# A change to a kernel

A Trainium2 kernel in raw Bass. Each change is traced through the code before it is run; then its result is given, and at the end why.

## The inputs

From the reference program:

~~~python
D_MODEL = 1024
BATCH = 1
SEQ = 256
DEPTH = 2
N_MIXERS = 2
WINDOWS = (128, 512, 2048)
DILATIONS = (1, 4, 16)
N_GROUPS = len(WINDOWS)
N_HEADS = 16
HEAD_DIM = D_MODEL // N_HEADS
ROPE_THETA = 10000.0
POOL_SIZES = (2, 4, 8, 16)
N_POOL_GROUPS = len(POOL_SIZES)
POOL_CH = D_MODEL // N_POOL_GROUPS
D_FF = ((8 * D_MODEL // 3 + 255) // 256) * 256
N_EXPERTS = 8
TOP_K = 2
D_FF_EXPERT = 7 * D_MODEL // 2
MOE_BLOCK = 256
RMS_EPS = 1e-6
MASK_VALUE = -1e30
kernel_name = 'hybrid_dilated_attn_pool_moe_trunk'
_drawn_inputs = setup_inputs
def setup_inputs(seed: int = 0) -> dict:
    key = jax.random.key(seed)
    ks = jax.random.split(key, 16)
    n_even = (DEPTH + 1) // 2
    n_odd = DEPTH // 2
    f32 = jnp.float32
    def nrm(k, shape, fan_in):
        return jax.random.normal(k, shape, f32) * (fan_in ** -0.5)
    def gain(k, shape):
        return 1.0 + 0.1 * jax.random.normal(k, shape, f32)
    return {
        'x': jax.random.normal(ks[0], (BATCH, SEQ, D_MODEL), f32),
        'mix_norm': gain(ks[1], (DEPTH, D_MODEL)),
        'ffn_norm': gain(ks[2], (DEPTH, D_MODEL)),
        'attn_w_qkv': nrm(ks[3], (n_even, D_MODEL, N_GROUPS * 3 * D_MODEL), D_MODEL),
        'attn_w_o': nrm(ks[4], (n_even, D_MODEL, D_MODEL), D_MODEL),
        'pool_w': nrm(ks[5], (n_odd, N_POOL_GROUPS, POOL_CH, POOL_CH), POOL_CH),
        'pool_scale': gain(ks[6], (n_odd, D_MODEL)),
        'dense_w_gate': nrm(ks[7], (n_even, D_MODEL, D_FF), D_MODEL),
        'dense_w_up': nrm(ks[8], (n_even, D_MODEL, D_FF), D_MODEL),
        'dense_w_down': nrm(ks[9], (n_even, D_FF, D_MODEL), D_FF),
        'moe_router': nrm(ks[10], (n_odd, D_MODEL, N_EXPERTS), D_MODEL),
        'moe_w_gate': nrm(ks[11], (n_odd, N_EXPERTS, D_MODEL, D_FF_EXPERT), D_MODEL),
        'moe_w_up': nrm(ks[12], (n_odd, N_EXPERTS, D_MODEL, D_FF_EXPERT), D_MODEL),
        'moe_w_down': nrm(ks[13], (n_odd, N_EXPERTS, D_FF_EXPERT, D_MODEL), D_FF_EXPERT),
        'final_norm': gain(ks[14], (D_MODEL,)),
    }
def setup_inputs(seed=0):
    import zlib
    import numpy as np
    out = dict(_drawn_inputs(seed))
    spreads = {}
    factors = {}
    for name, (base, spread) in spreads.items():
        noise = np.random.default_rng([zlib.crc32(name.encode()), seed]).standard_normal(out[name].shape)
        drawn = base * np.exp(spread * noise) if base else spread * noise
        out[name] = __import__('jax').numpy.asarray(drawn.astype(out[name].dtype))
    for name, factor in factors.items():
        out[name] = (out[name] * factor).astype(out[name].dtype)
    return out
~~~

## The kernel

This version passes the check below. Parts that the changes do not touch are left out, as marked.

~~~python
from contextlib import ExitStack
import concourse.bass as bass
from concourse import mybir
ALU = mybir.AluOpType
ACT = mybir.ActivationFunctionType
AX = mybir.AxisListType
F32 = mybir.dt.float32
F32R = mybir.dt.float32r
I32 = mybir.dt.int32
U32 = mybir.dt.uint32
P = 128
SEQ = 256
TT = SEQ // P
D = 1024
KD = D // P
GROUPS = 3
HEADS = 16
HD = 64
# ... lines 19 to 24 left out
E = 8
D_FFE = 3584
EB = 512
N_EB = D_FFE // EB
POOL_SIZES = (2, 4, 8, 16)
PG = len(POOL_SIZES)
# ... lines 31 to 34 left out
UNIT = 2048
RAW = 4
SPLIT = 3
N_QKV = QUARTERS * GROUPS * 3
U_WO = N_QKV
U_DENSE = U_WO + QUARTERS
U_POOL = U_DENSE + 3 * N_FB
U_MOE = U_POOL + 1
UE = 6 * N_EB
# ... lines 44 to 53 left out
for _b in range(N_EB):
# ... lines 55 to 57 left out
MOE_SEQ += [("down", N_EB - 1, 0), ("down", N_EB - 1, 1)]
# ... lines 59 to 66 left out
for _light in (True, False):
    _at = [_i for _i in range(1, E) if IS_WIDE[_i] != _light]
    for _n, _i in enumerate(_at):
# ... lines 70 to 118 left out
ORDER += [("scores", 12), ("piece", 0), ("piece", 1), ("piece", 2),
          ("split", U_WO + 2), ("turn", 12), ("scores", 13), ("piece", 3), ("turn out", 2),
          ("values", 12), ("piece", 4), ("split hi", U_WO + 3), ("turn", 13), ("scores", 14), ("piece", 5),
          ("split lo", U_WO + 3), ("values", 13), ("piece", 6), ("turn", 14), ("scores", 15), ("split hi", U_WO + 4),
          ("piece", 7), ("values", 14), ("piece", 8), ("turn", 15), ("part lo", 0), ("piece", 9), ("values", 15),
          ("turn out", 3), ("piece", 10), ("piece", 11), ("part lo", 1), ("piece", 12), ("piece", 13), ("piece", 14),
# ... lines 125 to 131 stand in the diff
    ctx = ExitStack()
    with ctx:
        def sb(name, shape, dt=F32, scope=ctx):
            return scope.enter_context(nc.sbuf_tensor(name, shape, dt))
        def sem(name):
            return ctx.enter_context(nc.semaphore(name))
# ... lines 138 to 146 left out
        x = sb("x", [P, TT, D])
        twin = ExitStack()
        hn = sb("hn", [P, TT, D], F32, twin)
        twin.close()
        hn_hi = sb("hn_hi", [P, TT, D], F32R)
        rows = sb("rows", [P, 2, D])
        gain_col = sb("gain_col", [P, 4, KD])
        ident = sb("ident", [P, P])
# ... lines 155 to 180 left out
        ssq = sb("ssq", [P, 3, 2, TT])
# ... lines 182 to 196 left out
        out_T = hn[:, :, :].rearrange("p t d -> p (t d)")
# ... lines 198 to 206 left out
        place = sb("place", [P, SEQ])
# ... lines 208 to 223 left out
        dh, dsg = (rows[:, 1, n * 512:(n + 1) * 512].rearrange("p (t n) -> p t n", t=TT) for n in range(2))
# ... lines 225 to 229 left out
        picked = rows[:, 0, :]
        y_rows = rows[:, 1, :]
        partial = rows[:, 1, 0:SEQ]
        pick_scaled = rows[:, 1, SEQ:SEQ + TT * WIDE].rearrange("p (t s) -> p t s", t=TT)
        hn_rows = nc.dram_tensor("hn_rows", (SEQ + P, D), F32, kind="Internal").ap()
        sums = nc.dram_tensor("sums", (SEQ + P, D), F32, kind="Internal").ap()
# ... lines 236 to 241 left out
        ps = [ctx.enter_context(nc.psum_tensor(f"bank{n}", [P, 512], F32)) for n in range(8)]
# ... lines 243 to 283 left out
        place_tr, place_ready = sem("place_tr"), sem("place_ready")
        y_scaled, y_right_scaled = sem("y_scaled"), sem("y_right_scaled")
        scattered, sums_back, x_summed, x_again = sem("scattered"), sem("sums_back"), sem("x_summed"), sem("x_again")
        scatter_done, rows_back, info_hi_ready = sem("scatter_done"), sem("rows_back"), sem("info_hi_ready")
        final_gain_landed = sem("final_gain_landed")
# ... lines 289 to 295 stand in the diff
            return units[u].rearrange("p (k n) -> p k n", k=2)
        def expert_source(j, e):
            return expert_units[j, bass.ds(e, 1)].rearrange("a p (k n) -> (a p) k n", k=2)
        ring = [extra[:, n, :] for n in range(2)]
        ring += [raw_more[:, n, :] for n in range(3)]
# ... lines 301 to 307 left out
        ring.append(hn[:, :, :].rearrange("p t d -> p (t d)"))
# ... lines 309 to 344 left out
        def rstd(m, t):
            return stat[:, m, 6 + t:7 + t]
        def halves(u, at, n):
            return w_hi[:, u % SPLIT, at:at + n], w_lo[:, u % SPLIT, at:at + n]
        def product(bank, hi, lo, w, start, stop):
            nc.tensor.matmul(bank, hi, w[0], start=start, stop=False)
            nc.tensor.matmul(bank, hi, w[1], start=False, stop=False)
            return nc.tensor.matmul(bank, lo, w[0], start=False, stop=stop)
        def output_of(c):
            if c < ASIDE:
                return aside[:, 2 * c, :], aside[:, 2 * c + 1, :]
            cols = slice(c * 512, (c + 1) * 512)
            return a_hi[:, cols], a_lo[:, cols]
# ... lines 358 to 361 left out
        def _(sp):
            def load(src, home):
                where, landed, _value = home
                sp.dma_start(where.rearrange("p (k n) -> p k n", k=src.shape[1]), src).then_inc(landed, 16)
            for q in range(4):
                part = slice(q * KD * SEQ // 4, (q + 1) * KD * SEQ // 4)
                sp.dma_start(xT[:, part], xT_in[:, part]).then_inc(xT_landed[q], 16)
                part = slice(q * UNIT // 4, (q + 1) * UNIT // 4)
                sp.dma_start(raw[:, 0, part], units[0][:, part]).then_inc(unit0_landed[q] if q < 3 else raw_landed[0], 16)
            def load_halves(u):
                for half, landed in ((0, first_half_landed[u - 1]), (1, raw_landed[u])):
                    part = slice(half * UNIT // 2, (half + 1) * UNIT // 2)
                    sp.dma_start(raw[:, u, part], units[u][:, part]).then_inc(landed, 16)
            load_halves(1)
            sp.dma_start(ident[:, :], ident_in).then_inc(ident_landed, 16)
            sp.dma_start(x[:, :, :], x_in.rearrange("(t p) d -> p t d", p=P)).then_inc(x_landed, 16)
            load_halves(2)
            for dst, src in ((cos[:, :], cos_in), (sin[:, :], sin_in)):
                sp.dma_start(dst, src).then_inc(tables_landed, 16)
            load(unit_source(3), home(3))
            sp.dma_start(mask[:, :, :], mask_in.rearrange("t p d -> p t d")).then_inc(mask_landed, 16)
            for dst, src in ((iota[:, :], iota_in),
                             (token_f32[:, :, :], token_in.rearrange("(t p) c -> p t c", p=P)),
                             (rows[:, 0, :], pool_scale[0:1, :].to_broadcast([P, D]))):
                sp.dma_start(dst, src).then_inc(consts_landed, 16)
            ahead = {30 + 4 * n: n for n in range(2)}
            ahead.update({U_DENSE + 4 + 3 * n: 2 + n for n in range(8)})
            for u in range(RAW, U_MOE):
                if u == 2 * RAW:
                    sp.wait_ge(tie_ready, MEMSETS)
                    for table, at in ((hn_rows, EMPTY), (sums, 0), (sums, P), (sums, EMPTY)):
                        for n in range(2):
                            sp.dma_start(table[at:at + P, n * EB:(n + 1) * EB], sg[:, :]).then_inc(empty_stored, 16)
                sp.wait_ge(lo_ready, u - RAW + 1)
                load(unit_source(u), home(u))
                if u in ahead:
                    n = ahead[u]
                    if n == 2:
                        sp.wait_ge(o_ready, N_STEP)
                    elif n == 5:
                        sp.wait_ge(unit_used, U_WO + ASIDE)
# ... lines 403 to 410 left out
            for n in range(len(ahead), MAIN):
                i, j = divmod(n, UE)
                if i and j == 0:
                    if i == 1:
                        sp.wait_ge(order_ready, 1)
                    e = sp.value_load(order_i[0:1, i:i + 1], min_val=0, max_val=E - 1)
                if n in released:
                    sp.wait_ge(*released[n])
                elif FREED[n] is not None:
                    sp.wait_ge(unit_used, U_MOE + FREED[n] + 1)
                load(expert_source(j, e), expert_home(i, j))
            def load_final_gain():
                sp.dma_start(rows[:, 0, :], final_norm.rearrange("(a n) -> a n", a=1).to_broadcast([P, D]))\
                    .then_inc(final_gain_landed, 16)
            sp.wait_ge(picked_tr, E - 1)
            load_final_gain()
            sp.wait_ge(routed, 1)
            more = sp.value_load(over_i[0:1, 0:1], min_val=0, max_val=1)
            def store_output():
                for n in range(2):
                    cols = slice(n * 512, (n + 1) * 512)
                    sp.wait_ge(hn_ready, TT + n + 1)
                    sp.dma_start(out[0:P, cols], hn[:, 0, cols]).then_inc(out_stored, 16)
                sp.wait_ge(out_stored, 16 * 2 * TT)
# ... lines 435 to 441 stand in the diff
                    with sp.Fori(0, E) as e:
                        i = e + E * (r + 1)
                        for j in range(UE):
                            sp.wait_ge(unit_used, U_MOE + i * UE + j - AGAIN + 1)
                            load(expert_source(j, e), expert_home(i, j))
                sp.wait_ge(scatter_done, E * (ROUNDS + 1))
                sp.dma_start(x[:, :, :], sums[0:SEQ, :].rearrange("(t p) d -> p t d", p=P)).then_inc(x_again, 16)
# ... lines 449 to 451 left out
        def _(pool):
# ... lines 453 to 459 left out
            for n in range(N_QKV * 2 // 3):
                pool.wait_ge(rope_read, n + 1)
                c, g, part = n // (2 * GROUPS), n // 2 % GROUPS, n % 2
                if c >= 2:
                    pool.wait_ge(scores_ready, 4 * (c - 1))
                nc.gpsimd.tensor_tensor(qkT[:, c % 2, part, g].rearrange("p a t -> p (a t)"), roped[:, n % 2],
                                        rot[:, n % 2], ALU.add).then_inc(rope_ready, 1)
# ... lines 467 to 476 left out
            pool.dma_start(hn_rows[0:SEQ, :].rearrange("(t p) d -> p t d", p=P), hn[:, :, :]).then_inc(rows_stored, 16)
# ... lines 478 to 488 left out
            def scatter(i, parity, wide, total):
                pool.wait_ge(y_scaled, i + 1)
                nc.gpsimd.indirect_dma_start(sums_halves[:, :], bass.IndirectOffsetOnAxis(ap=spots[:, parity, 0:1], axis=0),
                                             y_rows[:, 0:512], None, compute_op=ALU.add).then_inc(scattered, 16)
                if wide:
                    nc.gpsimd.indirect_dma_start(sums_parts[:, :], bass.IndirectOffsetOnAxis(ap=spots[:, parity, 1:2], axis=0),
                                                 y_rows[:, 512:768], None, compute_op=ALU.add).then_inc(scattered, 16)
# ... lines 496 to 503 left out
            pool.dma_start(hn[:, :, :], sums[0:SEQ, :].rearrange("(t p) d -> p t d", p=P)).then_inc(sums_back, 16)
# ... lines 505 to 516 left out
        def _(act):
# ... lines 518 to 520 left out
            def squares(m):
                nc.scalar.activation(hn[:, 0, :], x[:, 0, :], ACT.Square, accum_out=stat[:, m, 0:1]).then_inc(ss_ready, 1)
# ... lines 523 to 525 left out
            def split_turned(m, k):
                src = ps[4 + k // 2][:, k % 2 * SEQ:(k % 2 + 1) * SEQ]
                dst = a_hi[:, k * SEQ:(k + 1) * SEQ]
                nc.scalar.activation(dst, src, ACT.Copy, scale=gain_col[:, m, k:k + 1]).then_inc(a_hi_ready, 1)
# ... lines 530 to 537 left out
            for q in range(4):
                act.wait_ge(xT_landed[q], 16)
                for k in (2 * q, 2 * q + 1):
                    c = slice(k * SEQ, (k + 1) * SEQ)
                    nc.scalar.activation(a_hi[:, c], xT[:, c], ACT.Copy, scale=gain_col[:, 0, k:k + 1]).then_inc(a_hi_ready, 1)
# ... lines 543 to 560 left out
            for kind, n in ORDER:
# ... lines 562 to 581 left out
                elif kind == "scores":
                    for side in range(2):
# ... lines 584 to 588 left out
                        nc.scalar.activation(e_sb[:, side, :], s_sb[:, side, :], ACT.Exp, scale=SCALE,
                                             bias=softs[:, n % 2, 1, side:side + 1],
                                             accum_out=softs[:, n % 2, 2, side:side + 1]).then_inc(exp_ready, 1)
# ... lines 592 to 610 left out
            for s, (kind, b) in enumerate(DENSE_SEQ):
                if s and DENSE_SEQ[s - 1][0] == "second":
# ... lines 613 to 616 left out
                    for t in range(TT):
                        last = nc.scalar.activation(dsg[:, t, :], dense_bank(d, t)[:, 0:FB], ACT.Silu, scale=rstd(1, t))
# ... lines 619 to 630 left out
            junk = (sg[:, :], h[:, :], rows[:, 0, 0:512], rows[:, 0, 512:D])
            def square(m, t, n, q):
                nc.scalar.activation(junk[q], x[:, t, n * 512:(n + 1) * 512], ACT.Square, scale=D ** -0.5,
                                     accum_out=ssq[:, m - 2, n, t:t + 1]).then_inc(ssq_ready, 1)
            def split_token(n, t):
                cols = slice(n * 512, (n + 1) * 512)
                nc.scalar.activation(token_hi[:, t, cols], x[:, t, cols], ACT.Copy, scale=rstd(2, t)).then_inc(pool_hi_ready, 1)
# ... lines 638 to 657 left out
            for k in range(KD):
                if k % 2 == 0:
                    act.wait_ge(tr_ready, 4 + k // 2 + 1)
                nc.scalar.activation(a_hi[:, k * SEQ:(k + 1) * SEQ], window_bank(k), ACT.Copy,
                                     scale=gain_col[:, 2, k:k + 1]).then_inc(a_hi_ready, 1)
# ... lines 663 to 679 left out
            for t in range(TT):
                nc.scalar.activation(hn[:, t, :], x[:, t, :], ACT.Copy, scale=rstd(3, t)).then_inc(hn_ready, 1)
            load_table(ACT.Exp, 3)
            def softmax_exp():
                act.wait_ge(shifted_ready, 1)
                for t in range(TT):
                    nc.scalar.activation(route[:, t, 2, :], route[:, t, 1, :], ACT.Exp, scale=rstd(3, t)).then_inc(weights_exp, 1)
            def silu(i, b, wide):
                n = WIDE * 4 if wide else NEAR * 4
                if not isinstance(i, int) or i or b:
                    act.wait_ge(h_ready, i * N_EB + b)
                nc.scalar.activation(sg[:, 0:n], ps[2 + b % 2][:, 0:n], ACT.Silu).then_inc(silu_ready, 1)
            def hidden_near(i, b, wide):
                act.wait_ge(htr_ready, i * N_EB + b + 1)
# ... lines 694 to 698 left out
            def results(i, parity, wide):
# ... lines 700 to 703 left out
                last = nc.scalar.activation(y_rows[:, 0:512], ps[0][:, :], ACT.Copy, scale=slot_gate[:, parity, 0:1])
                if wide:
                    last = nc.scalar.activation(y_rows[:, 512:768], ps[1][:, 0:256], ACT.Copy, scale=slot_gate[:, parity, 1:2])
                last.then_inc(y_scaled, 1)
            def expert(i, parity, wide, last):
                for j, (kind, b, half) in enumerate(MOE_SEQ):
# ... lines 710 to 712 left out
                    if half == 1 and (kind == "gate" and b or kind == "down" and b == N_EB - 2):
                        hidden_near(i, b - 1 if kind == "gate" else b + 1, wide)
                    if last and (kind, b, half) == ("up", 2, 1):
                        act.wait_ge(place_tr, 1)
# ... lines 717 to 728 stand in the diff
                for n in range(2):
                    cols = slice(n * 512, (n + 1) * 512)
                    act.wait_ge(weighted_ready, n + 1)
                    nc.scalar.activation(hn[:, 1, cols], hn[:, 1, cols], ACT.Copy, scale=rstd(4, 1)).then_inc(out_ready, 1)
                    act.wait_ge(out_ready, n + 1)
                    act.dma_start(out[P:SEQ, cols], hn[:, 1, cols]).then_inc(out_stored, 16)
            softmax_exp()
            for k in range(0, KD, 2):
                act.wait_ge(gather_ready, k + 1)
                nc.scalar.activation(xg[:, k, :], first_bank(k), ACT.Copy, scale=gain_col[:, 3, k:k + 1])\
# ... lines 739 to 745 left out
            act.wait_ge(unit_used, U_MOE + MAIN)
            act.wait_ge(spots_ready, E)
            act.wait_ge(scatter_done, E - 1)
            nc.scalar.activation(y_rows[:, 0:256], ps[0][:, 0:256], ACT.Copy, scale=slot_gate[:, (E - 1) % 2, 0:1])\
# ... lines 750 to 763 stand in the diff
            def squares(m):
                nc.vector.tensor_tensor_reduce(out=hn[:, 1, :], in0=x[:, 1, :], in1=x[:, 1, :], scale=1.0, scalar=0.0,
                                               op0=ALU.mult, op1=ALU.add, accum_out=stat[:, m, 1:2])\
                    .then_inc(ss1_ready, 1)
            def mean(m):
                dve.wait_ge(ss1_ready, m + 1)
                dve.wait_ge(ss_ready, m + 1)
                nc.vector.tensor_scalar(stat[:, m, 2:2 + TT], stat[:, m, 0:TT], 1.0 / D, EPS, ALU.mult, ALU.add)\
# ... lines 772 to 776 left out
            def split_turned(m, before_these, tiles):
                for k in tiles:
                    if k % 2 == 0:
                        dve.wait_ge(a_hi_ready, before_these + k + 2)
                    cols = slice(k * SEQ, (k + 1) * SEQ)
                    nc.vector.scalar_tensor_tensor(a_lo[:, cols], ps[4 + k // 2][:, k % 2 * SEQ:(k % 2 + 1) * SEQ],
                                                   gain_col[:, m, k:k + 1], a_hi[:, cols].bitcast(F32),
                                                   ALU.mult, ALU.subtract).then_inc(a_lo_ready, 1)
            def part_lo(half):
                dve.wait_ge(hi_ready, U_DENSE + 1)
                c = slice(half * UNIT // 2, (half + 1) * UNIT // 2)
                part = nc.vector.tensor_tensor(w_lo[:, U_DENSE % SPLIT, c], home(U_DENSE)[0][:, c],
                                               w_hi[:, U_DENSE % SPLIT, c].bitcast(F32), ALU.subtract)
                if half:
                    part.then_inc(lo_ready, 1)
# ... lines 792 to 795 left out
            def add_piece(q):
# ... lines 797 to 801 left out
                cols = x[:, t, n * 512:(n + 1) * 512]
                nc.vector.tensor_tensor(cols, cols, ps[q % 2][:, :], ALU.add).then_inc(wo_added, 1)
            dve.wait_ge(gains_landed, 16)
            for q in range(4):
                for k in (2 * q, 2 * q + 1):
                    dve.wait_ge(a_hi_ready, k + 1)
                    c = slice(k * SEQ, (k + 1) * SEQ)
                    nc.vector.scalar_tensor_tensor(a_lo[:, c], xT[:, c], gain_col[:, 0, k:k + 1], a_hi[:, c].bitcast(F32),
                                                   ALU.mult, ALU.subtract).then_inc(a_lo_ready, 1)
# ... lines 811 to 832 left out
            for t in range(TT):
                nc.vector.tensor_scalar(diag[:, t, :], ident[:, :], rstd(0, t), None, ALU.mult).then_inc(diag_ready, 1)
# ... lines 835 to 838 left out
            for table in (cos, sin):
                nc.vector.tensor_tensor(table[:, :], table[:, :], ps[3][:, 0:SEQ], ALU.mult).then_inc(turns_ready, 1)
            split_lo(dve, 3)
            behind = None
            for kind, n in ORDER:
# ... lines 844 to 846 left out
                if kind == "unit":
                    if not is_v(n):
# ... lines 849 to 854 left out
                        bank = unit_bank(n)[:, :].rearrange("p (a t) -> p a t", a=2)
                        straight = roped[:, q % 2].rearrange("p (a t) -> p a t", a=2)
                        turned = rot[:, q % 2].rearrange("p (a t) -> p a t", a=2)
                        nc.vector.tensor_tensor(straight, bank, cos[:, :].unsqueeze(1).to_broadcast([P, 2, SEQ]), ALU.mult)
# ... lines 859 to 869 left out
                elif kind == "scores":
# ... lines 871 to 874 left out
                    for side in range(2):
# ... lines 876 to 879 left out
                        nc.vector.tensor_tensor_reduce(out=s_sb[:, side, :], in0=ps[3 + side][:, 0:SEEN], in1=mask[:, t, :],
                                                       scale=1.0, scalar=-3e38, op0=ALU.add, op1=ALU.max,
                                                       accum_out=softs[:, n % 2, 0, side:side + 1])\
                            .then_inc(masked_ready, 1)
                        dve.wait_ge(masked_ready, 2 * n + side + 1)
                        nc.vector.tensor_scalar(softs[:, n % 2, 1, side:side + 1], softs[:, n % 2, 0, side:side + 1],
                                                -SCALE, None, ALU.mult).then_inc(bias_ready, 1)
# ... lines 887 to 915 left out
            for s, (kind, b) in enumerate(DENSE_SEQ):
# ... lines 917 to 938 left out
                for g in {5: (0,), 4: (1,), 3: (2, 3)}.get(len(DENSE_SEQ) - s, ()):
# ... lines 940 to 942 left out
                    part = where[:, g * 512:(g + 1) * 512].rearrange("p (k n) -> p k n", k=2)
                    scale = rows[:, 0, g * 256:(g + 1) * 256].unsqueeze(1).to_broadcast([P, 2, D // PG])
                    nc.vector.tensor_tensor(part, part, scale, ALU.mult).then_inc(pool_w_scaled, 1)
# ... lines 946 to 953 left out
            def add_down(t, n):
# ... lines 955 to 958 left out
                cols = x[:, t, n * 512:(n + 1) * 512]
                nc.vector.tensor_tensor(cols, cols, ps[2 * t + n][:, :], ALU.add).then_inc(ffn_added, 1)
            def mean_of_tile(t):
                dve.wait_ge(ssq_ready, 2 * (t + 1))
                nc.vector.scalar_tensor_tensor(stat[:, 2, 2 + t:3 + t], ssq[:, 0, 0, t:t + 1], EPS, ssq[:, 0, 1, t:t + 1],
                                               ALU.add, ALU.add).then_inc(var_ready, 1)
# ... lines 965 to 968 left out
            def split_token(n, t, q):
                dve.wait_ge(pool_hi_ready, q + 1)
                cols = slice(n * 512, (n + 1) * 512)
                nc.vector.scalar_tensor_tensor(token_lo[:, t, cols], x[:, t, cols], rstd(2, t),
                                               token_hi[:, t, cols].bitcast(F32),
                                               ALU.mult, ALU.subtract).then_inc(pool_lo_ready, 1)
            def turned_lo(k):
                if k % 2 == 0:
                    dve.wait_ge(a_hi_ready, 2 * KD + QUARTERS + k + 2)
                cols = slice(k * SEQ, (k + 1) * SEQ)
                nc.vector.scalar_tensor_tensor(a_lo[:, cols], window_bank(k), gain_col[:, 2, k:k + 1], a_hi[:, cols].bitcast(F32),
                                               ALU.mult, ALU.subtract).then_inc(a_lo_ready, 1)
            def add_pooled(g, t):
# ... lines 982 to 985 left out
                cols = x[:, t, g * 256:(g + 1) * 256]
                nc.vector.scalar_tensor_tensor(cols, pool_bank(g, t), inv_count[:, t, g:g + 1], cols,
                                               ALU.mult, ALU.add).then_inc(pool_added, 1)
# ... lines 989 to 1015 left out
            dve.wait_ge(ssq_ready, 8)
# ... lines 1017 to 1059 left out
            def slots_known(i, parity, wide):
# ... lines 1061 to 1065 left out
                for part in range(2 if wide else 1):
                    at = SEQ + 4 * part
                    nc.vector.tensor_scalar(spots[:, parity, part:part + 1], ps[7][:, at:at + 1], float(2 * part + 2),
                                            token_f32[:, part, 1:2], ALU.mult, ALU.add)
                    last = nc.vector.tensor_reduce(slot_gate[:, parity, part:part + 1], ps[7][:, at + 1:at + 3], AX.X, ALU.add)
                last.then_inc(spots_ready, 1)
            def picked_tokens(i, wide):
                dve.wait_ge(picked_tr, i)
                gain = gain_col[:, 3, :]
                last = nc.vector.tensor_tensor(near_of(xg), ps[3][:, :].rearrange("p (c s t) -> p c s t", c=4, s=2),
                                               gain.rearrange("p (s c) -> p c s", s=2).unsqueeze(3).to_broadcast([P, 4, 2, NEAR]),
                                               ALU.mult)
                if wide:
                    last = nc.vector.tensor_tensor(far_of(xg), ps[5][:, 0:256].rearrange("p (c s t) -> p c s t", c=2, s=4),
                                                   gain.rearrange("p (s c) -> p c s", s=4).unsqueeze(3).to_broadcast([P, 2, 4, FAR]),
                                                   ALU.mult)
                last.then_inc(xg_ready, 1)
            def hidden(i, b, wide):
                n = WIDE * 4 if wide else NEAR * 4
                dve.wait_ge(silu_ready, i * N_EB + b + 1)
                if not isinstance(i, int) or i or b:
                    dve.wait_ge(htr_ready, i * N_EB + b)
                nc.vector.tensor_tensor(h[:, 0:n], sg[:, 0:n], ps[4 + b % 2][:, 0:n], ALU.mult).then_inc(h_ready, 1)
            def hidden_far(i, b, wide):
                dve.wait_ge(hT_near_ready, i * N_EB + b + 1)
# ... lines 1091 to 1096 left out
            def expert(i, wide, after):
                for j, (kind, b, half) in enumerate(MOE_SEQ):
# ... lines 1099 to 1101 left out
                    if half == 1 and (kind == "gate" and b or kind == "down" and b == N_EB - 2):
                        hidden_far(i, b - 1 if kind == "gate" else b + 1, wide)
                    after(kind, b, half)
            def after_unit(i):
                def after(kind, b, half):
# ... lines 1107 to 1111 left out
                    if i == E - 1:
                        if (kind, b, half) == ("gate", 4, 0):
                            dve.wait_ge(sums_back, 16)
                            for t in range(TT):
                                nc.vector.tensor_tensor(x[:, t, :], x[:, t, :], hn[:, t, :], ALU.add).then_inc(x_summed, 1)
# ... lines 1117 to 1121 left out
                    if (kind, b, half) == ("down", N_EB - 2, 0):
# ... lines 1123 to 1126 left out
            def by_position():
# ... lines 1128 to 1136 left out
                chain(nc.vector.tensor_reduce(light[:, 0, 1:E], square(1), AX.X, ALU.add))
                chain(nc.vector.tensor_tensor(square(0), light[:, 0, 1:E].unsqueeze(1).to_broadcast([P, n, n]),
                                              token_f32[:, 0, 3:2 + E].unsqueeze(2).to_broadcast([P, n, n]), ALU.is_equal))
                chain(nc.vector.tensor_tensor(square(1), square(0), iota[:, 0:n].unsqueeze(1).to_broadcast([P, n, n]), ALU.mult))
                chain(nc.vector.tensor_reduce(order_f[:, 1:E], square(1), AX.X, ALU.add))
                nc.vector.tensor_copy(order_i[:, 1:E], order_f[:, 1:E]).then_inc(order_ready, 1)
                for dst, natural in ((slot_at, slot1), (gate_at, gate_w)):
                    for t in range(TT):
                        nc.vector.tensor_tensor(square(1 + t), square(0), natural[:, t, 1:E].unsqueeze(1).to_broadcast([P, n, n]),
                                                ALU.mult).then_inc(route_step, 1)
                        steps[0] += 1
                    dve.wait_ge(route_step, steps[0])
                    for t in range(TT):
                        last = nc.vector.tensor_reduce(dst[:, t, 1:E], square(1 + t), AX.X, ALU.add)
                    chain(last)
                chain(nc.vector.tensor_scalar(light[:, 1, 1:E], light[:, 0, 1:E], float(N_LIGHT), float(FAR), ALU.is_lt, ALU.mult))
                nc.vector.tensor_scalar(beyond[:, :, 0], slot1[:, :, 0], -float(WIDE), None, ALU.add)
                for t in range(TT):
                    last = nc.vector.scalar_tensor_tensor(beyond[:, t, 1:E], slot1[:, t, 1:E], -float(WIDE), light[:, 1, 1:E],
                                                          ALU.add, ALU.add)
                chain(last)
                chain(nc.vector.tensor_scalar(far, beyond[:, :, :], 0.0, None, ALU.is_gt))
                nc.vector.tensor_reduce(over[:, 0:1], far, AX.XY, ALU.add).then_inc(over_ready, 1)
            infos = [0]
            def slot_table():
                infos[0] += 1
                nc.vector.tensor_copy(slot_info[:, :, :, 1], gate_at[:, :, :]).then_inc(info_hi_ready, 1)
                for c in (0, 3):
                    nc.vector.tensor_tensor(slot_info[:, :, :, c], token_f32[:, :, 0:1].to_broadcast([P, TT, E]),
                                            slot_at[:, :, :], ALU.subtract).then_inc(token_ready, 1)
# ... lines 1167 to 1187 stand in the diff
                                        ALU.is_equal, ALU.mult).then_inc(scaled_ready, 1)
            dve.wait_ge(counted, 1)
            nc.vector.tensor_copy(cnt[:, :], ps[1][:, TT * E:(TT + 1) * E]).then_inc(counts_read, 1)
            nc.vector.tensor_copy(slot_at[:, :, 0], slot1[:, :, 0])
            softmax_weights()
            for k in range(1, KD, 2):
                dve.wait_ge(gather_ready, k + 1)
                nc.vector.tensor_scalar(xg[:, k, :], first_bank(k), gain_col[:, 3, k:k + 1], None, ALU.mult)\
# ... lines 1196 to 1202 left out
            dve.wait_ge(routed, 1)
            more = dve.value_load(over_i[0:1, 0:1], min_val=0, max_val=1)
            expert(E - 1, IS_WIDE[E - 1], after_unit(E - 1))
            dve.wait_ge(scatter_done, E - 1)
# ... lines 1207 to 1220 stand in the diff
                    dve.wait_ge(scatter_done, E * (r + 1))
                    if r:
                        chain(nc.vector.tensor_scalar(slot_at[:, :, :], slot_at[:, :, :], -float(WIDE), None, ALU.add))
                    slot_table()
                    with dve.Fori(0, E) as e:
                        i = e + E * (r + 1)
                        pick_slots(i, bass.ds(e, 1))
# ... lines 1228 to 1234 stand in the diff
                for k in range(2):
                    for t in range(TT):
                        c = (2 * j + k) * P
                        last = nc.tensor.transpose(ps[4 + j][:, k * SEQ + t * P:k * SEQ + (t + 1) * P],
                                                   src[:, t, c:c + P], ident[:, :])
                last.then_inc(tr_ready, 1)
            def project(q):
# ... lines 1242 to 1246 left out
                elif q == 0:
# ... lines 1248 to 1250 left out
                for k in range(2):
                    at = k * SEQ + t * P
                    hi, lo = (half[:, at:at + P] for half in output_of(c))
                    last = product(ps[q % 2][:, :], hi, lo, halves(U_WO + c, k * D + n * 512, 512), k == 0, k == 1)
                last.then_inc(unit_used if q % 4 == 3 else piece_ready, 1)
            def full_unit(u, bank):
                for t in range(TT):
                    for k in range(KD):
                        hi, lo = act_of(k, t)
                        last = product(bank[:, t * QW:(t + 1) * QW], hi, lo, halves(u, k * QW, QW), k == 0, k == KD - 1)
                last.then_inc(unit_used, 1)
            def full_unit_turned(u, bank):
                for pair in range(2):
                    for k in range(KD):
# ... lines 1265 to 1274 left out
                        last = product(bank[:, pair * SEQ:(pair + 1) * SEQ], hi, lo, (a_hi[:, c], a_lo[:, c]),
                                       k == 0, k == KD - 1)
                last.then_inc(unit_used, 1)
            for kind, n in ORDER:
                if kind == "unit":
                    if n == 1:
                        pe.wait_ge(head_lo_ready, 4)
                    elif n:
# ... lines 1283 to 1286 left out
                    elif m is not None:
# ... lines 1288 to 1299 left out
                elif kind == "scores":
# ... lines 1301 to 1307 left out
                    for side in range(2):
                        part = slice(side * HD, (side + 1) * HD)
                        nc.tensor.matmul(ps[3 + side][:, 0:SEQ], qkT[part, c % 2, 0, 0, pair, t * P:(t + 1) * P],
                                         qkT[part, c % 2, 1, 0, pair, :], start=True, stop=True)
                    for g in (1, 2):
                        for half in range(2):
                            own = slice(t * P + half * CLASS, t * P + (half + 1) * CLASS)
                            at = SEQ + ((g - 1) ^ half) * CLASS
                            for side in range(2):
                                part = slice(side * HD, (side + 1) * HD)
                                last = nc.tensor.matmul(ps[3 + side][half * CLASS:(half + 1) * CLASS, at:at + CLASS],
                                                        qkT[part, c % 2, 0, g, pair, own], qkT[part, c % 2, 1, g, pair, own],
                                                        start=True, stop=True)
                    last.then_inc(scores_ready, 1)
                elif kind == "turn":
                    for side in range(2):
# ... lines 1324 to 1326 left out
                        for k in range(SEEN // P):
                            last = nc.tensor.transpose(ps[5 + side][:, k * P:(k + 1) * P],
                                                       e_sb[:, side, k * P:(k + 1) * P], ident[:, :])
                    last.then_inc(eT_tr, 1)
                elif kind == "values":
# ... lines 1332 to 1337 left out
                    nc.tensor.transpose(ps[2][:, 0:P], spread, ident[:, :]).then_inc(rinv_turned, 1)
# ... lines 1339 to 1489 left out
            def turn_hidden(i, b, wide):
                pe.wait_ge(h_ready, i * N_EB + b + 1)
                if not isinstance(i, int) or i or b:
                    pe.wait_ge(hT_near_ready, i * N_EB + b)
                    pe.wait_ge(hT_far_ready, i * N_EB + b)
# ... lines 1495 to 1525 left out
            def near_products(kind, b, half, where):
                for k in range(2 if kind == "down" else 4):
                    if kind == "down":
                        q, n = 2 * half + k, 512
                        first, final = b == 0 and q == 0, b == N_EB - 1 and q == 3
                    else:
                        q, n = 4 * half + k, HALF_COLS
                        first, final = q == 0, q == KD - 1
                    for s in range(2):
# ... lines 1535 to 1540 left out
                        last = nc.tensor.matmul(into, tokens, where[:, at:at + n], start=first, stop=final, skip_group_check=True)
                return last
            def far_products(kind, b, half, where):
                for k in range(2 if kind == "down" else 4):
                    if kind == "down":
                        q, n = 2 * half + k, 256
                        first, final = b == 0 and q == 0, b == N_EB - 1 and q == 3
                    else:
                        q, n = 4 * half + k, PART_COLS
                        first, final = False, q == KD - 1
                    for s in range(4):
# ... lines 1552 to 1557 left out
                        last = nc.tensor.matmul(into, tokens, where[:, at:at + n], start=first, stop=final, skip_group_check=True)
                return last
            def begin(i, j):
                kind, b, half = MOE_SEQ[j]
                if kind == "gate" and half == 0:
                    if b == 0 and (not isinstance(i, int) or i):
                        pe.wait_ge(xg_ready, i)
                    elif b > 1:
                        pe.wait_ge(h_ready, i * N_EB + b - 1)
                if kind == "down" and half == 0:
                    pe.wait_ge(hT_near_ready, i * N_EB + b + 1)
# ... lines 1569 to 1576 left out
            def narrow_unit(i, j):
                kind, b, half = MOE_SEQ[j]
                if kind == "down" and half == 0:
                    pe.wait_ge(hT_far_ready, i * N_EB + b + 1)
# ... lines 1581 to 1586 left out
            def narrow_expert(i, after):
                for j, (kind, b, half) in enumerate(MOE_SEQ):
# ... lines 1589 to 1592 left out
                    if (kind, b, half) == ("down", N_EB - 2, 0):
                        turn_hidden(i, N_EB - 1, False)
                        after(N_EB)
            def wide_expert(i, after):
                at = {entry: j for j, entry in enumerate(MOE_SEQ)}
                def down(b, between):
                    both = [at["down", b, half] for half in range(2)]
                    for half, j in enumerate(both):
                        where, landed, value = expert_home(i, j)
                        pe.wait_ge(landed, value)
                        if half == 0:
                            pe.wait_ge(hT_far_ready, i * N_EB + b + 1)
# ... lines 1605 to 1608 left out
                    for half, j in enumerate(both):
                        near_products("down", b, half, begin(i, j)).then_inc(unit_used, 1)
                def last_turns():
                    turn_hidden(i, N_EB - 1, True)
                    after(N_EB)
                for b in range(N_EB):
# ... lines 1615 to 1627 left out
                    if b:
                        down(b - 1, last_turns if b == N_EB - 1 else lambda: None)
                down(N_EB - 1, lambda: None)
            def expert(i, wide, after):
                if wide:
# ... lines 1633 to 1638 stand in the diff
                        pe.wait_ge(token_ready, 3)
                        slot_sums(0, slice(0, 1), IS_WIDE[0])
                    if i == 0 and b == 3:
                        pe.wait_ge(spots_ready, 1)
                        pe.wait_ge(over_ready, 1)
                        nc.tensor.matmul(ps[7][:, 0:1], ones[:, :], over[:, 0:1], start=True, stop=True).then_inc(overs_summed, 1)
                    if i < E - 1 and b == 4:
                        if i == 0:
                            pe.wait_ge(routed, 1)
# ... lines 1648 to 1653 stand in the diff
                        last.then_inc(place_tr, 1)
                return after
            def nothing_after(b):
                pass
            first_gather()
            for i in range(E):
                expert(i, IS_WIDE[i], after_turns(i))
            pe.wait_ge(place_ready, 1)
            pe.wait_ge(y_scaled, E)
# ... lines 1663 to 1674 stand in the diff
                        i = e + E * (r + 1)
                        slot_sums(i, bass.ds(e, 1), True)
                        turn_picked(i, True)
                        expert(i, True, nothing_after)
                pe.nop()
            with pe.Else():
                pe.nop()
def shape_constants():
# ... lines 1683 to 1701 left out
    for g, size in enumerate(POOL_SIZES):
# ... lines 1703 to 1706 left out
    ident = np.eye(P, dtype=np.float32)
# ... lines 1708 to 1715 left out
    return order, dict(mask_in=mask, cos_in=cos, sin_in=sin, ident_in=ident, iota_in=iota,
# ... lines 1717 to 1719 left out
def packed_units(arrays):
    import numpy as np
    def block(w, r, rows, c, cols):
        return w[r:r + rows, c:c + cols].reshape(rows // P, P, cols).transpose(1, 0, 2).reshape(P, UNIT)
    units = np.empty((U_MOE, P, UNIT), np.float32)
    for u in range(U_MOE):
        if u < U_WO:
            c, g, part = u // 9, u % 9 // 3, u % 3
            units[u] = block(arrays["attn_w_qkv"][0], 0, D, (g * 3 + part) * D + c * QW, QW)
        elif u < U_DENSE:
            units[u] = block(arrays["attn_w_o"][0], (u - U_WO) * QW, QW, 0, D)
        elif u < U_POOL:
            kind, b = DENSE_SEQ[u - U_DENSE]
            if kind == "down":
                units[u] = block(arrays["dense_w_down"][0], b * FB, FB, 0, D)
            else:
                half = 0 if kind == "first" else D // 2
                both = np.concatenate([arrays["dense_w_" + name][0][half:half + D // 2, b * FB:(b + 1) * FB] for name in ("gate", "up")],
                                      axis=1)
                units[u] = block(both, 0, D // 2, 0, 2 * FB)
        else:
            units[u] = arrays["pool_w"][0].reshape(KD, P, D // PG).transpose(1, 0, 2).reshape(P, UNIT)
    expert_units = np.empty((UE, E, P, UNIT), np.float32)
    for j, (kind, b, half) in enumerate(MOE_SEQ):
        for e in range(E):
            if kind == "down":
                expert_units[j, e] = block(arrays["moe_w_down"][0, e], b * EB + half * 256, 256, 0, D)
# ... lines 1747 to 1780 left out
~~~

## The check

Each version is built for the chip and then run in the instruction-level simulator with its race detector on. The run must end, and the outputs must be finite and agree with the reference within bounds. A version can fail by a data race, a semaphore race, a deadlock, NaN or inf, wrong values, a read of memory that it has not written, or a refusal by the build. The simulator fills memory that was never written with NaN and refuses most reads of bytes that still belong to an earlier tile. The race detector takes semaphore waits and drains, with what follows from them, as order. Queue order serves between TensorE's matmuls and transposes, except in the row-tile case below; on another engine it does not order a compute instruction's write after an earlier compute instruction's read, whatever the distance. It also counts as data races, when nothing orders them, two engines on one PSUM bank and 32-partition quadrant, reads included; two matmuls from different row tiles of one tiling mode into one bank and quadrant; and two Pool instructions in which different Q7 cores both read or both write the same 16 partitions, the cores being counted from each operand's start partition. A wait on an engine's compute instruction covers its earlier compute instructions. Most reads of SBUF or PSUM bytes last written under another tensor's name are refused, padding included.

## Change 1, to the kernel above

~~~diff
--- before.py
+++ after.py
@@ -125,7 +125,7 @@
           ("turn x", 0), ("piece", 15), ("split", U_WO + 5), ("turn x", 1), ("split", U_WO + 6)]
 CONSTS = 16 * 3
 EMPTY = SEQ
-SCATTER = ((0, 0, 7), (1, 0, 3), (0, 1, 6), (1, 1, 5))
+SCATTER = ((0, 1, 7), (1, 1, 3), (0, 0, 5), (1, 0, 2))
 def program(nc, x_in, xT_in, pool_scale, router, final_norm, units, expert_units, mask_in, cos_in, sin_in, ident_in, iota_in,
             upto_in, poolmat_in, inv_count_in, token_in,
             gain_col_in, out):
@@ -289,7 +289,8 @@
         token_ready, row_sum_ready, spots_ready = sem("token_ready"), sem("row_sum_ready"), sem("spots_ready")
         empty_stored, rows_stored, picked_landed, picked_tr = sem("empty_stored"), sem("rows_stored"), sem("picked_landed"), sem("picked_tr")
         ssq_ready, weighted_ready, out_ready = sem("ssq_ready"), sem("weighted_ready"), sem("out_ready")
-        scatter_ready, x_added, out_stored = sem("scatter_ready"), sem("x_added"), sem("out_stored")
+        x_added, x_copied, out_stored = sem("x_added"), sem("x_copied"), sem("out_stored")
+        piece_copied = sem("piece_copied")
         MEMSETS = 2 * E + 2
         block = ctx.enter_context(nc.Block())
         def unit_source(u):
@@ -435,7 +436,7 @@
             with sp.If(more == 0):
                 store_output()
             with sp.Else():
-                sp.wait_ge(x_added, 4)
+                sp.wait_ge(x_copied, 4)
                 sp.dma_start(sums[0:SEQ, :].rearrange("(t p) d -> p t d", p=P), x[:, :, :]).then_inc(rows_back, 16)
                 sp.wait_ge(unit_used, U_MOE + MAIN)
                 for r in range(ROUNDS):
@@ -717,12 +718,15 @@
                         nc.scalar.activation(place[:, :], ps[7][:, 0:SEQ], ACT.Copy).then_inc(place_ready, 1)
                 if not last:
                     results(i, parity, wide)
-            def finish(added, again):
+            def finish(again):
                 spots_of_junk = (hn[:, 0, 0:512], sg[:, :], hn[:, 0, 512:D], h[:, :])
-                for q, (n, t, _bank) in enumerate(SCATTER):
-                    act.wait_ge(added, 16 if again else q + 1)
-                    nc.scalar.activation(spots_of_junk[q], x[:, t, n * 512:(n + 1) * 512], ACT.Square, scale=D ** -0.5,
-                                         accum_out=ssq[:, 2, n, t:t + 1]).then_inc(ssq_ready, 1)
+                if again:
+                    act.wait_ge(x_again, 16)
+                for q, (n, t, bank) in enumerate(SCATTER[:3]):
+                    if not again:
+                        act.wait_ge(x_added, q + 1)
+                    nc.scalar.activation(spots_of_junk[q], x[:, t, n * 512:(n + 1) * 512] if again else ps[bank][:, :], ACT.Square,
+                                         scale=D ** -0.5, accum_out=ssq[:, 2, n, t:t + 1]).then_inc(ssq_ready, 1)
                 act.wait_ge(var_ready, 6)
                 nc.scalar.activation(stat[:, 4, 4:4 + TT], stat[:, 4, 2:2 + TT], ACT.Sqrt).then_inc(std_ready, 1)
                 act.wait_ge(rstd_ready, 6)
@@ -750,14 +754,14 @@
                 .then_inc(y_scaled, 1)
             load_table(ACT.Sqrt, 0)
             with act.If(more == 0):
-                finish(x_added, False)
+                finish(False)
             with act.Else():
                 load_table(ACT.Silu, 1)
                 for r in range(ROUNDS):
                     with act.Fori(0, E) as e:
                         expert(e + E * (r + 1), 0, True, False)
                 load_table(ACT.Sqrt, 0)
-                finish(x_again, True)
+                finish(True)
         @block.vector
         def _(dve):
             dve.wait_ge(tie_ready, MEMSETS)
@@ -1167,21 +1171,35 @@
                 dve.wait_ge(info_hi_ready, infos[0])
                 nc.vector.tensor_tensor(slot_info[:, :, :, 2], gate_at[:, :, :], slot_info[:, :, :, 1].bitcast(F32),
                                         ALU.subtract).then_inc(token_ready, 1)
-            def finish(added, n_added, loads):
-                dve.wait_ge(final_gain_landed, 16 * loads)
-                dve.wait_ge(added, n_added)
-                for n in range(2):
+            def finish(again):
+                def final(n, t):
+                    bank = [bank for m, s, bank in SCATTER if (m, s) == (n, t)][0]
+                    return x[:, t, n * 512:(n + 1) * 512] if again else ps[bank][:, :]
+                dve.wait_ge(final_gain_landed, 32 if again else 16)
+                if again:
+                    dve.wait_ge(x_again, 16)
+                def weight(n):
                     cols = slice(n * 512, (n + 1) * 512)
-                    nc.vector.tensor_tensor(hn[:, 1, cols], x[:, 1, cols], rows[:, 0, cols], ALU.mult).then_inc(weighted_ready, 1)
+                    if not again:
+                        dve.wait_ge(x_added, n + 1)
+                    nc.vector.tensor_tensor(hn[:, 1, cols], final(n, 1), rows[:, 0, cols], ALU.mult).then_inc(weighted_ready, 1)
+                weight(0)
+                if not again:
+                    dve.wait_ge(x_added, 4)
+                    nc.vector.tensor_copy(x[:, 0, 512:D], final(1, 0)).then_inc(piece_copied, 1)
+                    dve.wait_ge(piece_copied, 1)
+                nc.vector.tensor_tensor_reduce(out=h[:, :], in0=final(1, 0), in1=x[:, 0, 512:D], scale=1.0 / D, scalar=0.0,
+                                               op0=ALU.mult, op1=ALU.add, accum_out=ssq[:, 2, 1, 0:1]).then_inc(ssq_ready, 1)
                 dve.wait_ge(ssq_ready, 12)
                 nc.vector.scalar_tensor_tensor(stat[:, 4, 2:2 + TT], ssq[:, 2, 0, :], EPS, ssq[:, 2, 1, :], ALU.add, ALU.add)\
                     .then_inc(var_ready, 1)
+                weight(1)
                 dve.wait_ge(std_ready, 6)
                 nc.vector.reciprocal(stat[:, 4, 6:6 + TT], stat[:, 4, 4:4 + TT]).then_inc(rstd_ready, 1)
                 dve.wait_ge(rstd_ready, 6)
                 for n in range(2):
                     cols = slice(n * 512, (n + 1) * 512)
-                    nc.vector.scalar_tensor_tensor(hn[:, 0, cols], x[:, 0, cols], rstd(4, 0), rows[:, 0, cols],
+                    nc.vector.scalar_tensor_tensor(hn[:, 0, cols], final(n, 0), rstd(4, 0), rows[:, 0, cols],
                                                    ALU.mult, ALU.mult).then_inc(hn_ready, 1)
             for t in range(TT):
                 nc.vector.tensor_scalar(pick_scaled[:, t, :], iota[:, 0:WIDE], slot1[:, t, 0:1], rstd(3, t),
@@ -1207,14 +1225,12 @@
             dve.wait_ge(unit_used, U_MOE + MAIN)
             nc.vector.tensor_scalar(y_rows[:, 256:512], ps[1][:, 0:256], slot_gate[:, (E - 1) % 2, 0:1], None, ALU.mult)\
                 .then_inc(y_right_scaled, 1)
-            dve.wait_ge(x_summed, TT)
-            for q, (n, t, bank) in enumerate(SCATTER):
-                dve.wait_ge(scatter_ready, q + 1)
-                cols = x[:, t, n * 512:(n + 1) * 512]
-                nc.vector.tensor_tensor(cols, cols, ps[bank][:, :], ALU.add).then_inc(x_added, 1)
             with dve.If(more == 0):
-                finish(x_added, 4, 1)
+                finish(False)
             with dve.Else():
+                dve.wait_ge(x_added, 4)
+                for n, t, bank in SCATTER:
+                    nc.vector.tensor_copy(x[:, t, n * 512:(n + 1) * 512], ps[bank][:, :]).then_inc(x_copied, 1)
                 chain(nc.vector.tensor_copy(gate_at[:, :, :], gate_w[:, :, :]))
                 chain(nc.vector.tensor_copy(slot_at[:, :, :], beyond[:, :, :]))
                 for r in range(ROUNDS):
@@ -1228,7 +1244,7 @@
                         slots_known(i, 0, True)
                         picked_tokens(i, True)
                         expert(i, True, nothing_after)
-                finish(x_again, 16, 2)
+                finish(True)
         @block.tensor
         def _(pe):
             def turn(src, j):
@@ -1633,6 +1649,10 @@
                     wide_expert(i, after)
                 else:
                     narrow_expert(i, after)
+            def residual(q):
+                pe.wait_ge(x_summed, TT)
+                n, t, bank = SCATTER[q]
+                nc.tensor.matmul(ps[bank][:, :], ident[:, :], x[:, t, n * 512:(n + 1) * 512], start=True, stop=False)
             def after_turns(i):
                 def after(b):
                     if i == 0 and b == 2:
@@ -1648,6 +1668,12 @@
                         slot_sums(i + 1, slice(i + 1, i + 2), IS_WIDE[i + 1])
                     if i < E - 1 and b == N_EB:
                         turn_picked(i + 1, IS_WIDE[i + 1])
+                    if i == E - 1 and b == N_EB - 1:
+                        pe.wait_ge(place_ready, 1)
+                        for q in range(3):
+                            residual(q)
+                    if i == E - 1 and b == N_EB:
+                        residual(3)
                     if i == E - 1 and b == 2:
                         for t in range(TT):
                             last = nc.tensor.transpose(ps[7][:, t * P:(t + 1) * P], pick[:, t, 0, :].bitcast(F32), ident[:, :])
@@ -1663,12 +1689,12 @@
             pe.wait_ge(y_right_scaled, 1)
             for n, t, bank in SCATTER:
                 part = slice(n * NEAR, (n + 1) * NEAR)
-                nc.tensor.matmul(ps[bank][:, :], place[part, t * P:(t + 1) * P], y_rows[part, 0:512], start=True, stop=True)\
-                    .then_inc(scatter_ready, 1)
+                nc.tensor.matmul(ps[bank][:, :], place[part, t * P:(t + 1) * P], y_rows[part, 0:512], start=False, stop=True)\
+                    .then_inc(x_added, 1)
             pe.wait_ge(routed, 1)
             more = pe.value_load(over_i[0:1, 0:1], min_val=0, max_val=1)
             with pe.If(more != 0):
-                pe.wait_ge(x_added, 4)
+                pe.wait_ge(x_copied, 4)
                 for r in range(ROUNDS):
                     pe.wait_ge(token_ready, 6 + 3 * r)
                     with pe.Fori(0, E) as e:
~~~

### Trace

1. Hunks in order.
- `SCATTER`: the (n, t, bank) list becomes q0=(0,1,7), q1=(1,1,3), q2=(0,0,5), q3=(1,0,2). Bank 6 leaves and bank 2 enters.
- Semaphores: `scatter_ready` goes; `x_copied` and `piece_copied` come.
- SP Else: waits `x_copied` 4 instead of `x_added` 4.
- ACT `finish(again)`: three squares instead of four; without `again` they read `ps[7]`, `ps[3]`, `ps[5]` after `x_added` 1, 2, 3, writing junk to `hn[:,0,0:512]`, `sg`, `hn[:,0,512:D]`.
- ACT call sites: new arguments.
- DVE `finish(again)`: `final(n,t)` reads PSUM; `weight(0)` reads `ps[7]`; `ps[2]` is copied to `x[:,0,512:D]`; a `tensor_tensor_reduce` writes `h` and `ssq[:,2,1,0:1]`; `weight(1)` reads `ps[3]`; the last loop reads `ps[5]`, `ps[2]`.
- DVE tail: the wait on `x_summed` and four adds with their `scatter_ready` waits go; the Else copies four banks to `x`, raising `x_copied`.
- DVE call site in Else.
- PE `residual(q)`: waits `x_summed` 2, identity matmul of `x` into `ps[bank]`, `start=True, stop=False`.
- PE `after`: residuals 0 to 2 at i=7, b=6 after `place_ready` 1; residual 3 at b=7 (`N_EB` = 3584/512 = 7).
- PE scatter matmuls: `start=False`, raising `x_added`.
- PE If: waits `x_copied` 4.

2. Counts. `x_added` now rises on PE, 1 to 4, one per bank. `ssq_ready` stood at 8 before (`dve.wait_ge(ssq_ready, 8)`); three ACT squares give 11 and the DVE reduce 12, which matches `dve.wait_ge(ssq_ready, 12)`. That value needs every increment, so no mix of two engines meets it early. The slots written are ssq[2,0,1], [2,1,1], [2,0,0] by ACT and [2,1,0] by DVE: all four that the variance line reads.

3. Are the banks free when the residuals write? At i=7, b=6 the gate banks are `ps[2 + b % 2]` and the up banks `ps[4 + b % 2]`: b=6 uses 2 and 4, b=5 used 3 and 5.
- Banks 3 and 5: the last readers are `silu(7,5)` and `hidden(7,5)`. `after(N_EB)` is printed directly behind `turn_hidden(i, N_EB - 1, ...)`, so b=7 follows a wait on `h_ready` 7·7+6+1 = 56. That covers `hidden(7,6)`, which waited `silu_ready` 56, so bank 2 is free for residual 3.
- The call `after(6)` lies in omitted lines. If it follows `turn_hidden(7,5)`, the wait `h_ready` 55 frees banks 3 and 5; this cannot be confirmed from the printed code.
- Bank 7: ACT copies `ps[7][:, 0:SEQ]` to `place` and raises `place_ready`; the new `pe.wait_ge(place_ready, 1)` closes that. The DVE read in `slots_known` for expert 7 is in the flow of omitted lines.
- Whether omitted matmuls write 7, 3, 5 or 2 between residual and scatter is not visible; the printed down products land in `ps[0]`, `ps[1]` as read by `results`.

4. Accumulation. Each residual has `start=True` over a whole bank [128, 512], and the scatter matmul adds with `start=False` into the same 128 partitions and columns. The Trainium skill, "PSUM — Partial Sum Buffer", states that the first matmul clears the written bits over bank and quadrants and sets those it writes, and that later ones add where set. The sum is x plus the scattered rows, as the removed add gave. `x` is final once `x_summed` is 2, which the residual waits on. The scatter matmuls of n=0 and n=1 use different row slices but different banks (7, 5 against 3, 2). A scatter matmul follows its residual in the same bank, behind waits on `y_scaled` E and `y_right_scaled` 1; the lines that raise these wait `unit_used` U_MOE+MAIN, an increment of matmuls issued after the residuals, so the residual is covered.

5. Branch taken. `more` depends on the routing data. With `more == 0`, both engines run `finish(False)`. That path is traced first.

6. Bank 7, `finish(False)`. ACT, q=0: `act.wait_ge(x_added, q + 1)`, value 1, then `nc.scalar.activation(spots_of_junk[0], ... ps[7][:, :], ACT.Square, ...)`. DVE, `weight(0)`: `dve.wait_ge(x_added, n + 1)`, value 1, then `tensor_tensor(hn[:, 1, cols], final(0, 1), ...)`. `final(0,1)` selects the entry (0,1,7), so it is `ps[7][:, :]`. Both read all 128 partitions of bank 7. Does anything order the two reads?
- DVE waits before its read: `final_gain_landed` 16 (a DMA), `x_added` 1, and earlier `unit_used`, `scatter_done`. None is raised by or after ACT's square, since that square itself needs `x_added` 1, and its only increment is `ssq_ready`, which DVE waits on (12) three instructions later.
- ACT waits in `finish(False)` before its read: `x_added` 1 only. PE raised it after `y_right_scaled` 1, which is the DVE instruction before `weight(0)`, not `weight(0)` itself. `weighted_ready` is waited on by ACT only at the end of `finish`.
- No omitted line stands between: the diff prints `y_right_scaled`, `with dve.If(more == 0):` and `finish(False)` contiguously, and both `finish` bodies in full up to these reads.
So ScalarE and VectorE are released by the same increment onto the same bank and all four quadrants. The same skill page states that any two engines on one bank and quadrant collide, a ScalarE read with a VectorE read included, and the check counts this as a data race. In the passing version both engines read `x` in SBUF here, and only DVE read the banks.

7. Remaining accesses on this path.
- Bank 2: only DVE reads it, after `x_added` 4. The copy overwrites `x[:,0,512:D]`, read by residual 3, which `x_added` 4 covers. `piece_copied` orders the copy before the reduce. The reduce has one PSUM input and one SBUF input, which the page permits; the scale 1/D on v·v equals the square of v·D^-0.5.
- Bank 3: `weight(1)` comes after `ssq_ready` 12, which covers ACT's q=1 read. Bank 5 likewise.
- `h` as junk: its last reader is PE's `turn_hidden`, before `x_added` 4. With `again`, `x_again` comes after `scatter_done`.
- `hn[:,0,...]` junk from ACT precedes DVE's final write through `ssq_ready` 12.

8. Else path. DVE waits `x_added` 4 and copies four banks; SP and PE wait `x_copied` 4 before reading `x` or reusing banks. ACT reads no scatter bank there until rounds that PE gates. `finish(True)` reads SBUF only. This path shows no fault in the printed lines, so a run with `more == 1` would avoid step 6.

9. Weighing. The unordered ACT and DVE reads of `ps[7]` in step 6 occur on every schedule of the `more == 0` path, which is laid out as the main one, the extra rounds serving only slot overflow. The new operands are legal for their engines, and the counts agree. The place of `after(6)` and the `slots_known` read in step 3 would, if faulty, also be races on PSUM banks, met earlier. The forecast is a data race, a PSUM bank conflict on bank 7.

Verdict before the run: it fails with a data race (chance of passing: 7 in 100).

### Result

The version failed with a data race.

~~~text
PsumBankConflict: PSUM bank conflict (core 0): Activation READ(bank7) and the earlier DVE READ(bank7) both use PSUM bank 7, partitions 0-31, and nothing orders them: the earlier instruction is DVE instruction #710 and engine Activation is only synchronized with DVE instructions through #709.
Prior Instruction I-5972 : DVE TensorTensor wait:S[x_added]>=1 out=[dt.float32@hn_set+1024:[[2048, 128], [1, 512]]] in=[dt.float32@bank7_set:[[512, 128], [1, 512]], dt.float32@rows_set:[[2048, 128], [1, 512]]] op=AluOpType.mult  update:S[weighted_ready]++1
Current Instruction I-4339 : ACT Activation wait:S[x_added]>=1 out=[dt.float32@hn_set:[[2048, 128], [1, 512]], dt.float32@ssq_set+9:[[12, 128], [1, 1]]] in=[dt.float32@bank7_set:[[512, 128], [1, 512]], 0, 0.03125, 0] func=ActivationFunctionType.Square  update:S[ssq_ready]++1
~~~

## Trying a fix

Step 6 found it. DVE #710, I-5972, is `weight(0)`; ACT I-4339 is the square for q=0. Both wait only `x_added` 1 and read bank 7; ACT knows DVE through #709. One read must wait for the other: `ssq_ready` 9 marks the square's completion.

~~~diff
--- before.py
+++ after.py
@@ -1184,4 +1184,6 @@
                         dve.wait_ge(x_added, n + 1)
                     nc.vector.tensor_tensor(hn[:, 1, cols], final(n, 1), rows[:, 0, cols], ALU.mult).then_inc(weighted_ready, 1)
+                if not again:
+                    dve.wait_ge(ssq_ready, 9)
                 weight(0)
                 if not again:
~~~

`ssq_ready` stands at 8, and the next increment can only be ACT's bank 7 square, since DVE's own comes after the new wait. ACT needs only `x_added` 1 there, so no deadlock arises; its later increments follow the counted one in its queue. Banks 3 and 5 are already ordered by 12, and bank 2 is read by DVE alone. What remains is a later fault that the stopped run hid. Chance of passing: 88 in 100.

The patched version passed the check.

The run confirms that the order on bank 7 was all the check still lacked for the path it took; the patched version was not run on a chip. The patch cures the fault: the square's own increment now holds back `weight(0)`. It gives up the overlap of that square with `weight(0)` and the bank 2 copy and reduce queued behind it, and keeps the whole change.

## Why change 1 failed

The deciding rule is the check's: two engines on one PSUM bank and quadrant are a race, reads included, unless semaphore waits or drains, with what follows from them, order the two accesses. The Trainium skill, "PSUM — Partial Sum Buffer", agrees. In the kernel before the change only DVE read the scatter results in PSUM, and both `finish` bodies read `x` in SBUF.

A chip would be harmed where the reads overlap: the skill page reports `PSUM_COLLISION`, status 1004, and wrong data for a ScalarE read against a VectorE read (not run for this kernel).

The trace in hindsight. The forecast was right, and step 6 decided it. Step 3 rested on left-out lines for the place of `after(6)`, the `slots_known` read of bank 7 and other writers of banks 7, 3, 5 and 2; step 7's last reader of `h` did too. The patched version keeps the residuals and the `h` write unchanged and passes, which settles those doubts for the checker. The message shows that the `more == 0` path ran, settling step 5. No printed run shows the Else path of step 8.

To carry over. When a change makes ScalarE and VectorE read a result from PSUM instead of SBUF, list per bank and 32-partition quadrant which engines read it, and check that semaphore waits or drains, directly or through other engines, put one read after the other's completion. Two waits on the same producer increment do not by themselves order the two readers.
